# A change to a kernel

A Trainium2 kernel in Tile for eight cores. Each change is traced through the code before it is run; then its result is given, and at the end why.

## The inputs

From the reference program:

~~~python
D_MODEL = 1024
BATCH = 1
SEQ = 1024
DEPTH = 2
GRID_W = 64
N_HEADS = 16
N_KV_HEADS = 4
HEAD_DIM = D_MODEL // N_HEADS
GROUP = N_HEADS // N_KV_HEADS
Q_BLOCK = 128
ROPE_THETA = 10000.0
ATTN_QKV = N_HEADS * HEAD_DIM + 2 * N_KV_HEADS * HEAD_DIM
GLA_HEADS = 4
GLA_DK = D_MODEL // 2 // GLA_HEADS
GLA_DV = D_MODEL // GLA_HEADS
GLA_QK = GLA_HEADS * GLA_DK
GLA_V = GLA_HEADS * GLA_DV
GATE_RANK = 16
GATE_TAU = 16.0
GLA_CHUNK = 64
GLA_IN = 2 * GLA_QK + 2 * GLA_V + 2 * GATE_RANK
D_FF = 4 * D_MODEL
N_MIXERS = 2
N_ATTN = (DEPTH + 1) // 2
N_GLA = DEPTH // 2
EPS = 1e-6
kernel_name = 'hybrid_gqa_axialrope_bigla_sqrelu'
_drawn_inputs = setup_float32
def setup_float32(seed: int = 0) -> dict:
    key = jax.random.key(0)
    ks = jax.random.split(key, 16)
    nrm = lambda k, shape, fan_in: jax.random.normal(k, shape, jnp.float32) * (fan_in ** -0.5)
    gain = lambda k, shape: 1.0 + 0.05 * jax.random.normal(k, shape, jnp.float32)
    return {
        'x': jax.random.normal(ks[0], (BATCH, SEQ, D_MODEL), jnp.float32),
        'norm_mix': gain(ks[1], (DEPTH, D_MODEL)),
        'norm_mlp': gain(ks[2], (DEPTH, D_MODEL)),
        'attn_w_qkv': nrm(ks[3], (N_ATTN, D_MODEL, ATTN_QKV), D_MODEL),
        'attn_q_norm': gain(ks[4], (N_ATTN, HEAD_DIM)),
        'attn_k_norm': gain(ks[5], (N_ATTN, HEAD_DIM)),
        'attn_w_o': nrm(ks[6], (N_ATTN, N_HEADS * HEAD_DIM, D_MODEL), N_HEADS * HEAD_DIM),
        'gla_w_in': nrm(ks[7], (N_GLA, D_MODEL, GLA_IN), D_MODEL),
        'gla_w_gate_up': nrm(ks[8], (N_GLA, 2, GATE_RANK, GLA_QK), GATE_RANK),
        'gla_b_gate': 0.1 * jax.random.normal(ks[9], (N_GLA, 2, GLA_QK), jnp.float32),
        'gla_out_norm': gain(ks[10], (N_GLA, GLA_DV)),
        'gla_w_o': nrm(ks[11], (N_GLA, GLA_V, D_MODEL), GLA_V),
        'mlp_w_in': nrm(ks[12], (DEPTH, D_MODEL, D_FF), D_MODEL),
        'mlp_w_out': nrm(ks[13], (DEPTH, D_FF, D_MODEL), D_FF),
        'final_norm': gain(ks[14], (D_MODEL,)),
    }
def setup_float32(seed=0):
    import zlib
    import numpy as np
    out = dict(_drawn_inputs(seed))
    spreads = {}
    factors = {'attn_q_norm': 8.0, 'attn_k_norm': 8.0, 'gla_b_gate': 3.001, 'gla_out_norm': 2.938}
    for name, (base, spread) in spreads.items():
        noise = np.random.default_rng([zlib.crc32(name.encode()), seed]).standard_normal(out[name].shape)
        drawn = base * np.exp(spread * noise) if base else spread * noise
        out[name] = __import__('jax').numpy.asarray(drawn.astype(out[name].dtype))
    for name, factor in factors.items():
        out[name] = (out[name] * factor).astype(out[name].dtype)
    return out
def setup_inputs():
    return {k: jnp.asarray(v).astype(jnp.bfloat16) for k, v in setup_float32(0).items()}
~~~

## The kernel

This version passes the check below. Parts that the changes do not touch are left out, as marked.

~~~python
import numpy as np
import ml_dtypes
from concourse import mybir, bass
from concourse.libnrt import PhysicalAddress, get_dma_mask_from_physical, logical_to_physical_core_id
AF = mybir.ActivationFunctionType
OP = mybir.AluOpType
AX = mybir.AxisListType
ET = mybir.EngineType
F32 = mybir.dt.float32
BF = mybir.dt.bfloat16
F16 = mybir.dt.float16
GROUPS = [list(range(8))]
EPS = 1e-6
NBF = ml_dtypes.bfloat16
def input_shard_spec():
    return {"x": (None, ("core_a", "core_b", "hbm"), None), "mlp_w_in": (None, None, "hbm"),
            "mlp_w_out": (None, "hbm", None)}
OCOLS = [(0, 512), (512, 768), (768, 1024)]
def _peers(arm):
    me = arm.logical % 8
    base = arm.logical - me
    out = []
    for r in range(8):
        ph = logical_to_physical_core_id(base + r, arm.node_id_4, trn_type="TRN2")
        out.append((r, PhysicalAddress.from_phys(ph), get_dma_mask_from_physical(arm.pa.phys, ph)))
    return me, out
def _tables():
# ... lines 28 to 31 left out
    for d in range(128):
        e = d + 16 if (d % 32) < 16 else d - 16
        perm[e, d] = 1.0
        sgn[d] = -1.0 if (d % 32) < 16 else 1.0
    blk = np.zeros((128, 128), np.float32)
    blk[:64, :64] = 1 / 64
# ... lines 38 to 42 left out
    for c in range(8):
        pos = c * 128 + np.arange(128)
        p = np.where(isrow[:, None], (pos // 64)[None, :], (pos % 64)[None, :]).astype(np.float32)
        ang = (p * inv[d % 16][:, None]).astype(np.float32)
        rope[c, :, :128] = np.cos(ang)
        rope[c, :, 128:] = -np.sin(ang) * sgn[:, None]
    t["rope"] = rope.reshape(1024, 256)
    e64 = np.zeros((128, 128), np.float32)
# ... lines 51 to 53 left out
    t["c16"] = np.concatenate([eye, perm, e64, e0, eye * (-1 / 64)], axis=1).astype(np.float16)
    j = np.arange(128)[:, None]
    c = np.arange(128)[None, :]
    same = (j // 64) == (c // 64)
    s = 1 / 16
# ... lines 59 to 70 left out
    ).astype(NBF)
    t["mask"] = np.concatenate([(j <= c), (j >= c)], axis=1).astype(NBF)
    m = np.zeros((8, 8, 8, 2), np.float32)
    for me in range(8):
# ... lines 75 to 84 left out
def kernel(tc, ins, outs):
    nc = tc.nc
    V, S, T, G = nc.vector, nc.scalar, nc.tensor, nc.gpsimd
# ... lines 88 to 91 left out
    wp = tc.alloc_tile_pool(name="wp", bufs=12)
    cp = tc.alloc_tile_pool(name="cp", bufs=1)
    pp = tc.alloc_tile_pool(name="pp", bufs=1, space=bass.MemoryType.PSUM)
    ppa = tc.alloc_tile_pool(name="ppa", bufs=1, space=bass.MemoryType.PSUM)
    def psA(dt=F32, shape=(128, 1024)):
        return ppa.tile(list(shape), dt, tag="A", name="psA", bufs=2)
    def psB(dt=F32, shape=(128, 512)):
        return pp.tile(list(shape), dt, tag="B", name="psB", bufs=4)
    def ct(shape, dt, name, bufs=1):
        return cp.tile(list(shape), dt, name=name, tag=name, bufs=bufs)
    wdma = []
    gates = {}
    DEPTH = 2
    def after(i, j):
        tc.add_manual_dep(i, j.name, mybir.DependencyInfo(mybir.DependencyClass.Sync, mybir.DependencyReason.DATA),
                          reason="order")
    def behind(i, j):
        tc.add_manual_dep(i, j.name, mybir.DependencyInfo(mybir.DependencyClass.NoSync, mybir.DependencyReason.DATA),
                          reason="order")
    def load_w(src):
        t = wp.tile([128, 4096], BF, tag="w", name="w")
        a, n = src.shape[1], src.shape[2]
        v = t[:, : a * n].rearrange("p (a n) -> p a n", a=a)
        i = nc.sync.dma_start(out=v, in_=src).ins
        if len(wdma) >= DEPTH:
            after(i, wdma[-DEPTH])
        if len(wdma) in gates:
            after(i, gates.pop(len(wdma)))
        wdma.append(i)
        return v
    def bc(ap, n):
        return ap.unsqueeze(1).to_broadcast([128, n, ap.shape[-1]])
    ap_ = tc.alloc_tile_pool(name="ap", bufs=1)
    def at(shape, dt, name, bufs=1):
        return ap_.tile(list(shape), dt, name=name, tag=name, bufs=bufs)
# ... lines 127 to 150 left out
    nc.sync.dma_start(out=gst2[:, :], in_=ins["norm_mlp"].rearrange("l (k p) -> (l k) p", p=128))
    ident = cbf[:, 0:128]
    blk64 = cbf[:, 128:256]
    onesm = cbf[:, 256:384]
# ... lines 155 to 161 left out
    V.memset(epsT[:], EPS)
    def rsqrt(dst, src, tmp, scale=1.0):
        S.activation(tmp, src, AF.Ln, bias=epsT[0:src.shape[0]], scale=scale)
        S.activation(dst, tmp, AF.Exp, scale=-0.5)
    def norm_bc(sq, ps, name):
        for k in range(8):
            T.matmul(ps[:, 0:128], lhsT=onesm, rhs=sq[:, k, :], start=(k == 0), stop=(k == 7))
        tmp = ct([128, 128], F32, "rtmp")
        r = ct([128, 128], F32, name)
        rsqrt(r[:], ps[:, 0:128], tmp[:])
        return r
# ... lines 173 to 175 left out
    def token_scale():
        f = sqx[:].rearrange("p k t -> p (k t)")
        S.activation(f[:, 0:512], xin[:, 0:512], AF.Square, accum_out=ss[:, 0:1])
        V.scalar_tensor_tensor(f[:, 512:1024], xin[:, 512:1024], 1.0, xin[:, 512:1024], OP.mult, OP.mult,
                               accum_out=ss[:, 1:2])
        V.tensor_scalar(ss[:, 1:2], ss[:, 1:2], 1.0 / 1024, EPS, OP.mult, OP.add)
        S.activation(ss[:, 3:4], ss[:, 0:1], AF.Ln, bias=ss[:, 1:2], scale=1.0 / 1024)
        S.activation(ss[:, 2:3], ss[:, 3:4], AF.Exp, scale=-0.5)
        V.tensor_scalar(dg[:], ident, ss[:, 2:3], None, OP.mult)
    def scaled(hg, src, g):
        for k in range(8):
            G.tensor_scalar(hg[:, k, :], src[:, k, :], g[:, k:k + 1], 0.0, OP.mult, OP.add)
    def outp(acc, w2, src, k0, k1):
        if k1 < 8:
            order = [(d, k) for k in range(k0, k1) for d in range(8)]
        else:
            order = [(d, k) for d in range(8) for k in range(k0, k1)]
        for d, k in order:
            T.matmul(acc[d // 4][:, d % 4, :], lhsT=w2[d // 4][:, k, (d % 4) * 128:(d % 4 + 1) * 128], rhs=src[:, k, :],
                     start=(k == 0 and d % 4 == 0), stop=(k == 7 and d % 4 == 3))
    def residual(acc, hprev, hg, g, hname, halves=False):
        xg = ct([128, 8, 128], BF, "xg")
        h = ct([128, 8, 128], F32, hname)
        sq = ct([128, 8, 128], BF, "sq")
        def gained(ks):
            for k in ks:
                V.scalar_tensor_tensor(xg[:, k, :], acc[k // 4][:, k % 4, :], g[:, k:k + 1], hg[:, k, :],
                                       OP.mult, OP.add)
        if not halves:
            gained(range(8))
        for i in range(2):
            if halves:
                gained(range(i * 4, i * 4 + 4))
            V.tensor_add(h[:, i * 4:i * 4 + 4, :], acc[i][:], hprev[:, i * 4:i * 4 + 4, :])
            S.activation(sq[:, i * 4:i * 4 + 4, :], h[:, i * 4:i * 4 + 4, :], AF.Square)
        return xg, h, sq
# ... lines 212 to 225 left out
    vall_ = at([128, 8, 260], F16, "vall_")
    def gain_cols(dst, src, n):
        gps = psB()
        T.matmul(gps[:, 0:n], lhsT=src, rhs=ident[0:n, 0:n], start=True, stop=True)
        V.tensor_copy(dst, gps[:, 0:n])
    warm = at([128, 512], BF, "warm")
    V.memset(warm[:], 1.0)
    def warmup(n):
        wps = psA()
        for i in range(n):
            T.matmul(wps[:, 0:512], lhsT=warm[:, 0:128], rhs=warm[:], start=True, stop=True)
    ENG = {ET.PE, ET.DVE, ET.Activation, ET.Pool}
# ... lines 238 to 240 left out
    for g in range(4):
        lo = 64 if g % 2 == 0 else 0
        (V if g < 3 else G).memset(qa[g][lo:lo + 64, :, :], 0.0)
    for i in range(2):
        G.memset(mz[i][:], 0.0)
    def kzero(g):
        lo = 64 if g % 2 == 0 else 0
        G.memset(kaug[g][lo:lo + 64, :], 0.0)
        G.memset(kaug[g][lo:lo + 1, :], 64.0)
# ... lines 250 to 253 left out
    V.memset(dtab[:], 0.0)
    def touch(eng, rs, ss):
        if id(eng) not in pids:
            pids[id(eng)] = eng.partition_id()
        pid = pids[id(eng)]
        ec = 0 if eng is V else 8 if eng is S else 16
        for r in ss:
            dsel[id(eng), r] = nc.s_assert_within((pid + (7 - r)) >> 3, 0, 1)
        for r in rs:
            d = dirs[id(eng), r] = nc.s_assert_within((pid + (8 - r)) >> 3, 0, 1)
            (eng.copy if eng is S else eng.tensor_copy)(dcp[:, ec + r:ec + r + 1], dtab[:, bass.ds(d, 1)])
    warmup(8)
    token_scale()
    gain_cols(gT[:, 0:16], gst[:, :], 16)
    gain_cols(gq[:], qkn[:, :], 2)
    for k0, k1 in ((5, 8), (0, 4), (4, 5)):
        xps = psB(F32, (128, 4, 128))
        n = k1 - k0
        for k in range(k0, k1):
            T.matmul(xps[:, k - k0, :], lhsT=xin[:, k * 128:(k + 1) * 128], rhs=dg[:], start=True, stop=True)
        if k0 < 5:
            V.tensor_mul(xnT[:, k0:k1, :], xps[:, 0:n, :],
                         gmix[0][:, k0:k1].unsqueeze(2).to_broadcast([128, n, 128]))
        else:
            for k in range(k0, k1):
                S.activation(xnT[:, k, :], xps[:, k - k0, :], AF.Copy, scale=gmix[0][:, k:k + 1])
    warmup(3)
    def gain_tabs(i):
        V.tensor_scalar(rt[:, i, 0, :], rope[:, 0:128], gq[:, i:i + 1], None, OP.mult)
        V.tensor_scalar(rt[:, i, 1, :], rope[:, 128:256], gq[:, i:i + 1], None, OP.mult)
    def x_transp(ks):
        for k in ks:
            tp = psB(BF, (128, 2, 128))
            for kk in range(2):
                T.transpose(tp[:, kk, :], xin[:, (k + kk) * 128:(k + kk + 1) * 128], ident)
            S.copy(xT[:, k:k + 2, :], tp[:])
    v3 = lambda a: a.rearrange("p (n t) -> p n t", t=128)
    def rope_sq(P, w):
        sq = at([128, 512], BF, "rsq", 2)
        S.activation(sq[:, :w], P, AF.Square)
        return sq
    def rope_ab(P, n, which):
        ab = at([128, 2, 512], F16, "rab", 2)
        for u in range(2):
            V.tensor_mul(v3(ab[:, u, :n * 128]), v3(P), bc(rt[:, which, u, :], n))
        return ab
    def rope_ms(ms, sq, w):
        T.matmul(ms, lhsT=blk64, rhs=sq[:, :w], start=True, stop=True)
    def rope_rot(rot, ab, w):
        T.matmul(rot, lhsT=ident16, rhs=ab[:, 0, :w], start=True, stop=False)
        T.matmul(rot, lhsT=perm16, rhs=ab[:, 1, :w], start=False, stop=True)
    def rope_r(ms, w):
        tmp = at([128, 512], F32, "rtm", 2)
        rr = at([128, 512], F32, "rrr", 2)
        rsqrt(rr[:, :w], ms, tmp[:, :w])
        return rr
    def fill(n):
        f = psB()
        for _ in range(n):
            T.matmul(f[:], lhsT=warm[:, 0:128], rhs=warm[:], start=True, stop=True)
    def kmm(j):
        for k in range(8):
            T.matmul(kps[:, j, :], lhsT=w_k_[:, k, j * 128:(j + 1) * 128], rhs=xnT[:, k, :],
                     start=(k == 0), stop=(k == 7))
    def vmm(k0, k1):
        for k in range(k0, k1):
            T.matmul(vps_[:], lhsT=xnT[:, k, :], rhs=w_v_[:, k, :], start=(k == 0), stop=(k == 7))
    qp, qsq, qab, qms, qrot, qrr = ([None] * 4 for _ in range(6))
    def q_mm(g, k0=0, k1=8):
        if k0 == 0:
            qp[g] = psB(F32, (128, 4, 128))
        for k in range(k0, k1):
            for i in range(2):
                c = i * 128
                T.matmul(qp[g][:, i, :], lhsT=wq0[g][:, k, c:c + 128], rhs=xnT[:, k, :],
                         start=(k == 0 and i == 0), stop=(k == 7 and i == 1))
    def q_ab(g):
        f = qp[g][:, 0:2, :].rearrange("p i t -> p (i t)")
        qsq[g] = rope_sq(f, 256)
        qab[g] = rope_ab(f, 2, 0)
    def q_ms(g, split=False):
        if split:
            qms[g], qrot[g] = psB()[:, 0:256], psB()[:, 0:256]
        else:
            f = qp[g][:].rearrange("p i t -> p (i t)")
            qms[g], qrot[g] = f[:, 256:512], f[:, 0:256]
        rope_ms(qms[g], qsq[g], 256)
    def q_rr(g):
        qrr[g] = rope_r(qms[g], 256)
    def q_rot(g):
        rope_rot(qrot[g], qab[g], 256)
    def q_out(g):
        p0 = 64 * (g % 2)
        for u in range(2):
            a = slice(64 * u, 64 * u + 64)
            V.tensor_mul(qa[g][p0:p0 + 64, u:u + 3:2, :], v3(qrot[g][a, :]), v3(qrr[g][a, 0:256]))
    def kall(g, r0, r1):
        j = g // 2
        return kall_[:, r0:r1, j * 128:(j + 1) * 128]
    def kcopy(g):
        lo = 0 if g % 2 == 0 else 64
        G.tensor_copy(kaug[g][lo:lo + 64, :].rearrange("p (r t) -> p r t", r=8), kall(g, 0, 8)[lo:lo + 64])
    nc.sync.dma_start(out=c16[:, 256:640], in_=tabs["c16"][:, 256:640])
    gain_tabs(1)
    kps = psB(F32, (128, 2, 128))
    kmm(0)
    kmm(1)
# ... lines 361 to 364 left out
    q_mm(0, 0, 4)
    kms, krot = psB(), psB()
    rope_ms(kms[:, 0:256], ksq, 256)
    q_mm(0, 4, 8)
# ... lines 369 to 372 left out
    with tc.collective(replica_groups=GROUPS, shared_outs=[kall_[:], vall_[:]], sems=2) as cc:
        inck = cc.remote_dma_broadcast_einops(kall_[:], mine_k[:], remote_sem=cc.sems[0], repeat="R p f -> S p R f")
        vps_ = psB(F32, (128, 256))
        vmm(0, 4)
        q_ms(0, True)
# ... lines 378 to 401 left out
    def s1(g, i):
        ro = 64 if g % 2 == 0 else 0
        ps = psA()
        for hf in range(2):
            T.matmul(ps[:, hf * 512:(hf + 1) * 512], lhsT=qa[g][:, i, :], rhs=kall(g, hf * 4, hf * 4 + 4),
                     start=True, stop=True)
        V.reduce_max(mz[g % 2][:, i, ro:ro + 1], ps[:], axis=AX.X)
    def mrow(g, i0=0, i1=4):
        ro = 64 if g % 2 == 0 else 0
        mr = psB()
        for ii in range(i0, i1):
            T.matmul(mr[:, ii * 128:(ii + 1) * 128], lhsT=mz[g % 2][:, ii, :], rhs=identn,
                     start=(ii == i0), stop=(ii == i1 - 1))
        S.copy(qa[g][ro:ro + 1, i0:i1, :].rearrange("p i t -> p (i t)"), mr[ro:ro + 1, i0 * 128:i1 * 128])
    pvt = {}
    def s2(g, r, i0=0, i1=4):
        ps = psB()
        n = (i1 - i0) * 128
        T.matmul(ps[:, :n], lhsT=kaug[g][:, r * 128:(r + 1) * 128],
                 rhs=qa[g][:, i0:i1, :].rearrange("p i t -> p (i t)"), start=True, stop=True)
        pt = at([128, 4, 128], F16, "pt", 4)
        S.activation(pt[:, i0:i1, :].rearrange("p a c -> p (a c)"), ps[:, :n], AF.Exp, scale=0.125)
        return pt, i0, i1
    def pvm(g, r, job):
        pt, i0, i1 = job
        if r == 0 and i0 == 0:
            pvt[g] = psB(F32, (128, 4, 65))
        pv = pvt[g]
        va = vall_[:, r, g * 65:(g + 1) * 65]
        for i in range(i0, i1):
            T.matmul(pv[:, i, :], lhsT=pt[:, i, :], rhs=va, start=(r == 0 and i == 0), stop=(r == 7 and i == 3))
        if i1 < 4:
            return
# ... lines 435 to 439 left out
    sT = ct([128, 8, 128], F16, "sT")
    def transp(dst, src, k, idn, dt):
        tp = psB(dt, (128, 2, 128))
        for kk in range(2):
            T.transpose(tp[:, kk, :], src[:, (k + kk) * 128:(k + kk + 1) * 128], idn)
        S.copy(dst[:, k:k + 2, :], tp[:])
    def later():
        kcopy(2)
        kcopy(3)
        scaled(hgx, xT, gmlp[0])
    ppc_ = []
    def psC(dt=F32, shape=(128, 512)):
        return ppc_[0].tile(list(shape), dt, tag="C", name="psC", bufs=4)
    if True:
        pend = []
        def chunk(g, r, *hs):
            pend.append((g, r, s2(g, r, *hs)))
            if len(pend) > 2:
                pvm(*pend.pop(0))
# ... lines 459 to 501 left out
        def op1(d, k):
            T.matmul(acc[d // 4][:, d % 4, :], lhsT=w_o[d // 4][:, k, (d % 4) * 128:(d % 4 + 1) * 128],
                     rhs=sT[:, k, :], start=(k == 0 and d % 4 == 0), stop=False)
        nxt = 10
        for n in range(4, 16):
# ... lines 507 to 513 left out
            elif not ppc_:
                ppa.release()
                ppc_.append(tc.alloc_tile_pool(name="ppc", bufs=1, space=bass.MemoryType.PSUM, reuse_waits="tile"))
                acc = [psC(F32, (128, 4, 128)) for _ in range(2)]
            if n == 11:
                touch(V, range(4), (0, 1, 2, 3))
            if i == 3 and g < 3:
                mrow(g + 1)
            for r in (2 * i, 2 * i + 1):
                chunk(g, r)
                if n == 5 and r == 2:
                    q_rot(3)
                    q_out(3)
# ... lines 527 to 539 left out
        while opl:
            op1(*opl.pop(0))
        outp(acc, w_o, sT, 6, 8)
    front.__exit__(None, None, None)
    x1, h1, sq1 = residual(acc, xT, hgx, gmlp[0], "h1")
    ap_.release()
    def pair_send(dst, src):
        with tc.collective(replica_groups=GROUPS, alternate_barrier_sems=True, shared_outs=[dst], sems=1) as cc:
            for arm in tc.SwitchCoreId([ET.Pool]):
                me, ps = _peers(arm)
                r, pa, msk = ps[me ^ 1]
                trig = cc.remote_dma(dst, src, remote_sem=cc.sems[0], pid=pa.pnc, routing_id=pa.rid,
                                     dma_engine_mask=msk)
            cc.wait_inc(cc.sems[0], 16, acquire=[dst])
        return trig
    mq = tc.alloc_tile_pool(name="mq", bufs=1)
    def mt_(shape, dt, name, bufs=1):
        return mq.tile(list(shape), dt, name=name, tag=name, bufs=bufs)
    def mlp(layer, xg, h, sq, last):
# ... lines 559 to 567 left out
        def inproj(b, x, kouter=False):
            hp = psB(F32, (128, 4, 128))
            for n in range(32):
                j, k = (n % 4, n // 4) if kouter else (n // 8, n % 8)
                T.matmul(hp[:, j, :], lhsT=wi[b][:, k, j * 128:(j + 1) * 128], rhs=x[:, k, :],
                         start=(n == 0) if kouter else (k == 0), stop=(k == 7 and (j == 3 or not kouter)))
            return hp
        def outb(acc, b, hh, first, fin, tok=False):
            def one(j, d):
                if tok:
                    T.matmul(acc[d][:], lhsT=hh[:, j, :], rhs=wo[b][:, j, d * 512:(d + 1) * 512],
                             start=(first and b == 0 and j == 0), stop=(fin and b == 3 and j == 3))
                else:
                    T.matmul(acc[d // 4][:, d % 4, :], lhsT=wo[b][:, j, d * 128:(d + 1) * 128], rhs=hh[:, j, :],
                             start=(first and b == 0 and j == 0 and d % 4 == 0),
                             stop=(fin and b == 3 and j == 3 and d % 4 == 3))
            nd = 2 if tok else 8
            if b < 3:
                for j in range(4):
                    for d in range(nd):
                        one(j, d)
            else:
                for d in range(nd):
                    for j in range(4):
                        one(j, d)
        def evac(b, hp):
            t = mt_([128, 4, 128], BF, "mt", 2)
            V.scalar_tensor_tensor(t[:], hp[:], 0.0, bc(r[:], 4), OP.max, OP.mult)
            hh = mt_([128, 4, 128], BF, "mo", 4)
            S.activation(hh[:], t[:], AF.Square)
            return hh
        def evac_p(hp):
            t = mt_([128, 4, 128], BF, "mt", 2)
            S.activation(t[:], hp[:], AF.Relu)
            hh = mt_([128, 4, 128], BF, "mp", 3)
            V.tensor_mul(hh[:], t[:], t[:])
            return hh
        own = [inproj(0, xg, True), inproj(1, xg)]
        nps = psB()
        r = norm_bc(sq, nps, "rm")
        r2 = mt_([128, 128], F32, "r2m")
# ... lines 609 to 624 left out
        if last:
            hb = ct([128, 8, 128], BF, "xin")
            V.tensor_mul(rcs[:], rcv[:].rearrange("p (n t) -> p n t", t=128), bc(r2[:], 8))
            V.tensor_add(hb[:], h[:], rcs[:])
            acc = [psC(F32, (128, 512)) for _ in range(3)]
            def ocols(d, b0, b1):
                c0, c1 = OCOLS[d]
                for b in range(b0, b1):
                    for j in range(4):
                        T.matmul(acc[d][:, 0:c1 - c0], lhsT=own[b][:, j, :], rhs=wo[b][:, j, c0:c1],
                                 start=(b == 0 and j == 0), stop=False)
            def hcols(d):
                c0, c1 = OCOLS[d]
                for k in range(c0 // 128, c1 // 128):
                    T.matmul(acc[d][:, k * 128 - c0:k * 128 - c0 + 128], lhsT=hb[:, k, :], rhs=ident,
                             start=False, stop=(k == c1 // 128 - 1))
            ocols(0, 0, 4)
# ... lines 642 to 646 left out
            hcols(2)
        else:
            acc = [psC(F32, shape) for _ in range(2)]
            for b in range(3):
                outb(acc, b, own[b], True, False)
            V.tensor_mul(rcs[:], rcv[:].rearrange("p (n t) -> p n t", t=128), bc(r2[:], 8))
            V.tensor_add(h[:], h[:], rcs[:])
            outb(acc, 3, own[3], True, True)
        return acc
    PE_ORDER = tc.manual_schedule(engines={mybir.EngineType.PE})
    hg1 = ct([128, 8, 128], F32, "hg1")
    with PE_ORDER:
        acc = mlp(0, x1, h1, sq1, False)
    scaled(hg1, h1, gmix[1])
    gp = tc.alloc_tile_pool(name="gp", bufs=1)
    def gt(shape, dt, name, bufs=1, tag=None):
        return gp.tile(list(shape), dt, name=name, tag=tag or name, bufs=bufs)
    def g2k(shape, dt, name):
        return gt(shape, dt, name, 4, "t2k")
    gw = ins["gla_w_in"][0].rearrange("(k p) n -> p k n", p=128)
    def late_load(out, in_):
        after(nc.sync.dma_start(out=out, in_=in_).ins, wdma[-4])
    late_load(cbf[:, 384:1152], tabs["cbf"][:, 384:1152])
    wz = gt([128, 8, 64], BF, "wz")
    G.memset(wz[:], 0.0)
    for i in range(2):
        late_load(wz[:, :, i * 32:i * 32 + 16], gw[:, :, 3072 + i * 16:3088 + i * 16])
    wg = gt([64, 2, 2, 256], BF, "wg")
    G.memset(wg[:], 0.0)
    for i in range(2):
        late_load(wg[i * 32:i * 32 + 16, :, i, :], ins["gla_w_gate_up"][0, i].rearrange("p (a c) -> p a c", a=2))
        late_load(wg[i * 32 + 16:i * 32 + 17, :, i, :],
                  ins["gla_b_gate"][0, i:i + 1, :].rearrange("p (a c) -> p a c", a=2))
    mask = gt([128, 2, 128], BF, "mask")
    late_load(mask[:].rearrange("p a b -> p (a b)"), tabs["mask"][:, :])
    segt = gt([128, 136], F32, "segt")
    segm = segt[:, 0:128].rearrange("p (a b) -> p a b", a=8)
    late_load(segt[:], tabs["segm"][bass.ds(pid_sp * 128, 128), :])
    gout = gt([2, 128], BF, "gout")
    goT = gt([128, 2], F32, "goT")
    late_load(gout[:], ins["gla_out_norm"][0].rearrange("(a b) -> a b", b=128))
    gfin = gt([128, 1024], BF, "gfin")
# ... lines 689 to 691 left out
    def proj_tok(ps, w, k0=0, k1=8):
        for k in range(k0, k1):
            T.matmul(ps, lhsT=x2[:, k, :], rhs=w[:, k, :], start=(k == 0), stop=(k == 7))
    def mm_t(w, ps, h0, h1):
        for h in range(h0, h1):
            for k in range(8):
                T.matmul(ps[:, h, :], lhsT=w[:, k, h * 128:(h + 1) * 128], rhs=x2[:, k, :],
                         start=(k == 0), stop=(k == 7))
# ... lines 700 to 702 left out
    w_qg = load_w(gw[:, :, 0:512])
    w_go = [load_w(ins["gla_w_o"][0].rearrange("(k p) n -> p k n", p=128)[:, :, t * 512:(t + 1) * 512]) for t in range(2)]
    dE = gt([128, 2, 4, 256], F32, "dE")
    dN = gt([128, 2, 4, 128], F32, "dN")
    ltot = gt([128, 2, 4], F32, "ltot")
    kseg = gt([128, 2, 512], BF, "kseg")
    lg = gt([128, 2, 512], BF, "lg")
    vb = gt([128, 1024], BF, "vb")
    st = gt([128, 2, 1024], BF, "st")
    kr = gt([128, 4, 128], F32, "kr")
    qr = gt([128, 4, 128], F32, "qr")
    hg2 = ct([128, 8, 128], F32, "hg")
    rtk = gt([128, 1], F32, "rtk")
    rtkt = gt([128, 1], F32, "rtkt")
    lall = gt([128, 8, 8], F32, "lall")
    def ring(name):
        return wp.tile([128, 4096], BF, tag="w", name=name)
    st8 = [ring("st8")[:].rearrange("p (r f) -> p r f", r=8) for _ in range(2)]
    land = [ring("land")[:].rearrange("p (r f) -> p r f", r=8) for _ in range(2)]
    AB = [(0, 64), (64, 128)]
    qe = gt([128, 2, 4, 128], BF, "qe")
    ke = gt([128, 2, 4, 128], BF, "ke")
    kb = gt([128, 512], F16, "kb", 1, "kx")
    id16 = gt([128, 128], F16, "id16")
    G.tensor_copy(id16[:], ident)
    qs = gt([128, 8, 128], BF, "qs")
    wx = gt([128, 8, 4, 16], F32, "wx")
    ws = gt([128, 8, 4], F32, "ws")
    wse = gt([128, 8, 4], F32, "wse")
    qx = [[gt([128, 2, 128], BF, "qx%d_%d" % (s, hp)) for hp in range(2)] for s in range(8)]
    ort = gt([128, 4], F32, "ort")
    oss = gt([128, 4], F32, "oss")
    orr = gt([128, 4], F32, "orr")
    sTb = ct([128, 8, 128], BF, "sT")
    with tc.manual_schedule(engines={ET.PE, ET.DVE, ET.Activation, ET.Pool}):
        x2, h2, sq2 = residual(acc, h1, hg1, gmix[1], "h2", True)
        scaled(hg2, h2, gmlp[1])
        kp = psB()
        proj_tok(kp[:], w_k)
        zp = psB()
        for k in range(8):
            T.matmul(zp[0:64, 0:128], lhsT=wz[:, k, :], rhs=x2[:, k, :], start=(k == 0), stop=(k == 7))
        vps = [None, None]
        vps[0] = psB()
        gps = psB()
        T.matmul(gps[:, 0:2], lhsT=gout[:, :], rhs=ident[0:2, 0:2], start=True, stop=True)
        V.tensor_copy(goT[:], gps[:, 0:2])
        proj_tok(vps[0][:], w_v[0], 0, 1)
        r2 = norm_bc(sq2, psC(), "r2")
        rps = psC()
        for k in range(8):
            T.matmul(rps[:, 0:1], lhsT=sq2[:, k, :], rhs=onesm[:, 0:1], start=(k == 0), stop=(k == 7))
        rsqrt(rtk[:], rps[:, 0:1], rtkt[:])
        for i in range(2):
            V.tensor_mul(zT[i * 32:i * 32 + 16, :], zp[i * 32:i * 32 + 16, 0:128], r2[i * 32:i * 32 + 16, :])
        proj_tok(vps[0][:], w_v[0], 1, 6)
        hc = [slice(0, 256), slice(256, 512)]
        lps = [psC(F32, (128, 2, 256)) for _ in range(2)]
        for hp in range(2):
            T.matmul(lps[hp][:], lhsT=zT[:], rhs=wg[:, hp], start=True, stop=True)
        S.activation(kb[:], kp[:], AF.Copy, scale=rtk[:])
        la = [g2k([128, 2, 256], F32, "la") for _ in range(2)]
        S.activation(la[0][:], lps[0][:], AF.Abs)
        V.tensor_scalar(la[1][:], lps[1][:], -1.0, None, OP.mult)
        V.tensor_tensor(la[1][:], la[1][:], lps[1][:], OP.max)
        for i in range(2):
            S.activation(la[i][:], la[i][:], AF.Exp, scale=-1.0)
            S.activation(la[i][:], la[i][:], AF.Ln, bias=1.0)
        proj_tok(vps[0][:], w_v[0], 6, 8)
        V.tensor_scalar(vb[:, 0:512], vps[0][:], rtk[:], None, OP.mult)
        qps = psB(F32, (128, 4, 128))
        mm_t(w_qg, qps, 0, 4)
        V.scalar_tensor_tensor(lg[:, :, hc[0]], lps[0][:], 0.0, la[0][:], OP.min, OP.subtract)
        V.scalar_tensor_tensor(qr[:], qps[:], 128 ** -0.5, bc(r2[:], 4), OP.mult, OP.mult)
        V.scalar_tensor_tensor(lg[:, :, hc[1]], lps[1][:], 0.0, la[1][:], OP.min, OP.subtract)
        vps[1] = psB()
        kep = [psC(F32, (128, 2, 256)) for _ in range(2)]
        kE = [g2k([128, 2, 256], F32, "kE") for _ in range(2)]
        for hp in range(2):
            for i in range(2):
                T.matmul(kep[hp][:, i, :], lhsT=tsm[i], rhs=lg[:, i, hc[hp]], start=(i == 0), stop=(i == 1))
            S.activation(kE[hp][:], kep[hp][:], AF.Exp)
            if hp == 0:
                ktp = psB(F16, (128, 4, 128))
                for h in range(4):
                    T.transpose(ktp[:, h, :], kb[:, h * 128:(h + 1) * 128], id16[:])
                S.copy(kr[:], ktp[:])
                proj_tok(vps[1][:], w_v[1], 0, 4)
        tot = psC()
        for i in range(2):
            c0 = 255 if i == 0 else 192
            for h in range(4):
                T.matmul(tot[:, i * 4 + h:i * 4 + h + 1], lhsT=lg[:, i, h * 128:(h + 1) * 128],
                         rhs=tmat[i][:, c0:c0 + 1], start=(i == 0 and h == 0), stop=(i == 1 and h == 3))
        def ksegm(hp):
            V.scalar_tensor_tensor(kseg[:, :, hc[hp]], bc(kp[:, hc[hp]], 2), rtk[:], kE[hp][:], OP.mult, OP.mult)
        ksegm(0)
        V.tensor_copy(ltot[:].rearrange("p a b -> p (a b)"), tot[:, 0:8])
        ksegm(1)
        bps = {}
        kx = gt([128, 2, 4, 128], BF, "kx")
        def bdecay(i, fill=None):
            for hp in range(2):
                if hp and fill:
                    fill()
                bp = psC(F32, (128, 2, 256))
                for h in range(2):
                    hh = hp * 2 + h
                    T.matmul(bp[:, h, :], lhsT=lg[:, i, hh * 128:(hh + 1) * 128], rhs=tmat[i],
                             start=(h == 0), stop=(h == 1))
                bps[i, hp] = bp
        def bexp_e(i, hp):
            S.activation(dE[:, i, hp * 2:hp * 2 + 2], bps[i, hp][:], AF.Exp)
        def bexp_n(i):
            for hp in range(2):
                S.activation(dN[:, i, hp * 2:hp * 2 + 2], bps[i, hp][:, :, 0:128], AF.Exp, scale=-1.0)
        def states(hp):
            for i in range(2):
                sp_ = psB(F32, (128, 2, 256))
                for h in range(2):
                    hh = hp * 2 + h
                    T.matmul(sp_[:, h, :], lhsT=kseg[:, i, hh * 128:(hh + 1) * 128], rhs=vb[:, hh * 256:(hh + 1) * 256],
                             start=(h == 0), stop=(h == 1))
                f = sp_[:].rearrange("p h v -> p (h v)")
                (V.tensor_copy if i == 0 else S.copy)(st[:, i, hp * 512:(hp + 1) * 512], f)
        def spread(hp):
            for r in range(8):
                eng = S if r > 6 - hp else G if r > 4 and not hp else V
                (eng.copy if eng is S else eng.tensor_copy)(
                    st8[hp][:, r, :], st[:, bass.ds(dirs[id(eng), r], 1), hp * 512:(hp + 1) * 512].rearrange("p a f -> p (a f)"))
        def q_e(i, hp):
            c = slice(hp * 2, hp * 2 + 2)
            V.tensor_mul(qe[:, i, c], qr[:, c], dE[:, i, c, 0:128])
        def q_f(i, c0, c1):
            b0, b1 = AB[1 - i]
            V.tensor_mul(qs[:, (1 - i) * 4 + c0:(1 - i) * 4 + c1, b0:b1], qr[:, c0:c1, b0:b1], dE[:, i, c0:c1, 192:256])
        def q_c(i):
            a0, a1 = AB[i]
            V.tensor_copy(qs[:, (1 - i) * 4:(2 - i) * 4, a0:a1], qe[:, i, :, a0:a1])
        def k_x(i, c0, c1):
            a0, a1 = AB[i]
            G.tensor_mul(kx[:, i, c0:c1, a0:a1], kr[:, c0:c1, a0:a1], dE[:, i, c0:c1, 128:192])
        def k_e(i):
            G.tensor_mul(ke[:, i], kr[:], dN[:, i])
        def k_c(i):
            b0, b1 = AB[1 - i]
            V.tensor_copy(kx[:, i, :, b0:b1], ke[:, i, :, b0:b1])
        ips = [None, None]
        def intra_mm(i):
            ps = ips[i] = psB(F32, (128, 4, 128))
            (a0, a1), (b0, b1) = AB if i == 0 else AB[::-1]
            for h in range(4):
                T.matmul(ps[:, h, a0:a1], lhsT=ke[:, i, h, :], rhs=qe[:, i, h, a0:a1], start=(h == 0), stop=False)
                T.matmul(ps[:, h, b0:b1], lhsT=kx[:, i, h, :], rhs=qe[:, i, h, b0:b1], start=False, stop=(h == 3))
        def qsel(s, hp, eng):
            off = dsel[id(eng), s] * 4
            if eng is S:
                for h in range(hp * 2, hp * 2 + 2):
                    S.activation(qx[s][hp][:, h % 2, :], qs[:, bass.ds(off + h, 1), :].rearrange("p a t -> p (a t)"),
                                 AF.Copy, scale=wse[:, s, h:h + 1])
            else:
                eng.tensor_mul(qx[s][hp][:], qs[:, bass.ds(off + hp * 2, 2), :],
                               wse[:, s, hp * 2:hp * 2 + 2].unsqueeze(2).to_broadcast([128, 2, 128]))
        bdecay(0)
        with tc.collective(replica_groups=GROUPS, shared_outs=[lall[:], land[0], land[1]], sems=3) as cc:
            inc0 = cc.remote_dma_broadcast_einops(lall[:], ltot[:].rearrange("p a b -> p (a b)"), remote_sem=cc.sems[0],
                                                  repeat="R p f -> S p R f")
            S.activation(dE[:, 0, 0:2], bps[0, 0][:], AF.Exp)
            k_x(0, 0, 2)
            states(0)
            S.activation(dE[:, 0, 2:4], bps[0, 1][:], AF.Exp)
            proj_tok(vps[1][:], w_v[1], 4, 8)
            S.activation(vb[:, 512:1024], vps[1][:], AF.Copy, scale=rtk[:])
            spread(0)
            k_x(0, 2, 4)
            q_e(0, 0)
            q_f(0, 0, 2)
            q_e(0, 1)
            inc1 = cc.remote_dma_broadcast_einops(land[0], st8[0], remote_sem=cc.sems[1], rearrange="R P S F -> S P R F")
            bexp_n(0)
            rpp = [psC() for _ in range(2)]
            proj_tok(rpp[0][:], w_r[0], 0, 3)
            cc.wait_inc(cc.sems[0], inc0, acquire=[lall[:]])
            l16 = lall[:].rearrange("p r (d h) -> p h (r d)", h=4)
            G.tensor_mul(wx[:], segm.unsqueeze(2).to_broadcast([128, 8, 4, 16]),
                         l16.unsqueeze(1).to_broadcast([128, 8, 4, 16]))
            states(1)
            q_f(0, 2, 4)
            q_c(0)
            k_e(0)
            bdecay(1, lambda: proj_tok(rpp[0][:], w_r[0], 3, 8))
            bexp_e(1, 0)
            spread(1)
            bexp_e(1, 1)
            bexp_n(1)
            k_x(1, 0, 4)
            inc2 = cc.remote_dma_broadcast_einops(land[1], st8[1], remote_sem=cc.sems[2], rearrange="R P S F -> S P R F")
            gates[len(wdma)] = cc.last_trigger.ins
            V.tensor_reduce(ws[:], wx[:], axis=AX.X, op=OP.add)
            V.tensor_add(ws[:], ws[:], segt[:, 128:136].unsqueeze(2).to_broadcast([128, 8, 4]))
            S.activation(wse[:], ws[:], AF.Exp)
            proj_tok(rpp[1][:], w_r[1])
            sil = g2k([128, 1024], BF, "sil")
            q_e(1, 0)
            q_e(1, 1)
            q_f(1, 0, 4)
            q_c(1)
            k_c(0)
            am = [gt([128, 4, 128], BF, "am%d" % i, tag=("wz", "am1")[i]) for i in range(2)]
            intra_mm(0)
            S.preload_act_table_set("silu_and_others")
            for t in range(2):
                S.activation(sil[:, t * 512:(t + 1) * 512], rpp[t][:], AF.Silu, scale=rtk[:])
            k_e(1)
            for s in (0, 1, 2, 3):
                qsel(s, 0, V)
            qsel(5, 0, S)
            S.preload_act_table_set("natural_log_exp_and_others")
            k_c(1)
            qsel(7, 0, V)
            for s, hp in ((4, 0), (6, 0), (4, 1), (5, 1), (6, 1)):
                qsel(s, hp, G)
            cc.wait_inc(cc.sems[1], inc1, acquire=[land[0]])
            cc.wait_inc(cc.sems[2], inc2, acquire=[land[1]])
        ops = [psB(F32, (128, 2, 256)) for _ in range(2)]
        ob = g2k([128, 1024], BF, "ob")
        def inter(hp, *slots):
            for s in slots:
                for h in range(2):
                    T.matmul(ops[hp][:, h, :], lhsT=qx[s][hp][:, h, :], rhs=land[hp][:, s, h * 256:(h + 1) * 256],
                             start=(s == 0 and h == 0), stop=False)
        def fin_mm(hp):
            op = ops[hp]
            for h in range(2):
                hh = hp * 2 + h
                T.matmul(op[:, h, :], lhsT=am[0][:, hh, :], rhs=vb[:, hh * 256:(hh + 1) * 256],
                         start=False, stop=(h == 1))
        def fin_norm(hp):
            op = ops[hp]
            for h in range(2):
                hh = hp * 2 + h
                osq = gt([128, 256], BF, "osq", 2)
                S.activation(osq[:], op[:, h, :], AF.Square, accum_out=oss[:, hh:hh + 1])
            c = slice(hp * 2, hp * 2 + 2)
            rsqrt(orr[:, c], oss[:, c], ort[:, c], scale=1.0 / 256)
        def fin_out(hp):
            op = ops[hp]
            for h in range(2):
                hh = hp * 2 + h
                V.scalar_tensor_tensor(ob[:, hh * 256:(hh + 1) * 256], op[:, h, :], orr[:, hh:hh + 1],
                                       sil[:, hh * 256:(hh + 1) * 256], OP.mult, OP.mult)
        def o_transp(hp):
            for j in range(2):
                tp = psB(BF, (128, 2, 128))
                for kk in range(2):
                    k = hp * 4 + 2 * kk + j
                    T.transpose(tp[:, kk, :], ob[:, k * 128:(k + 1) * 128], ident)
                dst = sTb[:, hp * 4 + j:hp * 4 + j + 3:2, :]
                if j == 0 and hp:
                    S.activation(dst, tp[:], AF.Copy, scale=goT[:, j:j + 1])
                else:
                    V.tensor_scalar(dst, tp[:], goT[:, j:j + 1], None, OP.mult)
        inter(0, 0, 1, 2, 3)
        intra_mm(1)
        inter(0, 4, 7, 5, 6)
        for i in range(2):
            V.tensor_mul(am[i][:], ips[i][:], bc(mask[:, i, :], 4))
        V.tensor_add(am[0][:], am[0][:], am[1][:])
        for s in (0, 1, 2, 3, 7):
            qsel(s, 1, V)
        fin_mm(0)
        fin_norm(0)
        fin_out(0)
        inter(1, 0, 4, 1, 5, 2, 6, 3, 7)
        fin_mm(1)
        acc = [psC(F32, (128, 4, 128)) for _ in range(2)]
        fin_norm(1)
        o_transp(0)
        fin_out(1)
        outp(acc, w_go, sTb, 0, 1)
        outp(acc, w_go, sTb, 2, 3)
        outp(acc, w_go, sTb, 1, 2)
        o_transp(1)
        outp(acc, w_go, sTb, 3, 4)
        outp(acc, w_go, sTb, 4, 8)
    x3, h3, sq3 = residual(acc, h2, hg2, gmlp[1], "h1")
    pid3 = nc.partition_id(engines=[ET.SP, ET.Activation, ET.Pool])
    with tc.manual_schedule(engines={mybir.EngineType.PE}):
        fin = mlp(1, x3, h3, sq3, True)
    fss = gt([128, 3], F32, "fss")
    fs1 = gt([128, 1], F32, "fs1")
    frt = gt([128, 1], F32, "frt")
    fr = gt([128, 1], F32, "fr")
    fo = g2k([128, 1024], BF, "fo")
    fg = [g2k([128, 512], F32, "fg") for _ in range(2)]
    fgc = [fg[0][:], fg[1][:, 0:256], fg[1][:, 256:512]]
    with tc.manual_schedule(engines={ET.DVE, ET.Activation}):
        for t in range(3):
            c0, c1 = OCOLS[t]
            fsq = gt([128, 512], BF, "fsq", 1)
            S.activation(fsq[:, 0:c1 - c0], fin[t][:, 0:c1 - c0], AF.Square, accum_out=fss[:, t:t + 1])
            if t == 1:
                V.tensor_add(fs1[:], fss[:, 0:1], fss[:, 1:2])
                V.tensor_scalar(fs1[:], fs1[:], 1.0 / 1024, EPS, OP.mult, OP.add)
            V.tensor_mul(fgc[t], fin[t][:, 0:c1 - c0], gfin[:, c0:c1])
        S.activation(frt[:], fss[:, 2:3], AF.Ln, bias=fs1[:], scale=1.0 / 1024)
        S.activation(fr[:], frt[:], AF.Exp, scale=-0.5)
        S.activation(fo[:, 0:384], fg[0][:, 0:384], AF.Copy, scale=fr[:])
        V.tensor_scalar(fo[:, 384:512], fg[0][:, 384:512], fr[:], None, OP.mult)
        V.tensor_scalar(fo[:, 512:1024], fg[1][:], fr[:], None, OP.mult)
    fin8 = [ring("fin8")[:].rearrange("p (r f) -> p r f", r=4) for _ in range(2)]
    with tc.collective(replica_groups=GROUPS, shared_outs=fin8, sems=7) as cc:
        for arm in tc.SwitchCoreId([mybir.EngineType.Pool]):
            me, ps = _peers(arm)
            r, pa, msk = ps[0]
            if me:
                cc.remote_dma(fin8[me // 4][:, me % 4, :], fo[:], remote_sem=cc.sems[me - 1],
                              pid=pa.pnc, routing_id=pa.rid, dma_engine_mask=msk)
            else:
                cc.wait_entry_barrier(synchronizes=fin8)
                for r in range(1, 8):
                    cc.wait_inc(cc.sems[r - 1], 16 if r < 4 else 8, acquire=[fin8[r // 4][:, r % 4, :]])
    with tc.If(pid3 == 0):
        for eng, rs in ((nc.sync, (0, 1, 4, 7)), (S, (5, 3)), (G, (2, 6))):
            for r in rs:
                eng.dma_start(out=out[0, r * 128:(r + 1) * 128, :], in_=fin8[r // 4][:, r % 4, :] if r else fo[:])
    gp.release()
    mq.release()
    ppc.release()
    pp.release()
    cp.release()
    wp.release()
~~~

## The check

Each version is built for the chip and then run in the instruction-level simulator with its race detector on. The run must end, and the outputs must be finite and agree with the reference within bounds. A version can fail by a data race, a semaphore race, a deadlock, NaN or inf, wrong values, a read of memory that it has not written, or a refusal by the build. The simulator fills memory that was never written with NaN and refuses most reads of bytes that still belong to an earlier tile. Tile gives a tile its slot at its first write; tiles of one tag take their slots in the order in which the code first writes them, while other ready work may be reordered; a deadlock over slots is found when the kernel is built. The race detector takes semaphore waits and drains, with what follows from them, as order. Queue order serves between TensorE's matmuls and transposes, except in the row-tile case below; on another engine it does not order a compute instruction's write after an earlier compute instruction's read, whatever the distance. It also counts as data races, when nothing orders them, two engines on one PSUM bank and 32-partition quadrant, reads included; two matmuls from different row tiles of one tiling mode into one bank and quadrant; and two Pool instructions in which different Q7 cores both read or both write the same 16 partitions, the cores being counted from each operand's start partition. A wait on an engine's compute instruction covers its earlier compute instructions. Most reads of SBUF or PSUM bytes last written under another tensor's name are refused, padding included.

## Change 1, to the kernel above

~~~diff
--- before.py
+++ after.py
@@ -908,7 +908,7 @@
             q_f(1, 0, 4)
             q_c(1)
             k_c(0)
-            am = [gt([128, 4, 128], BF, "am%d" % i, tag=("wz", "am1")[i]) for i in range(2)]
+            am = [[gt([128, 2, 128], BF, "am%d%d" % (i, hp)) for i in range(2)] for hp in range(2)]
             intra_mm(0)
             S.preload_act_table_set("silu_and_others")
             for t in range(2):
@@ -935,7 +935,7 @@
             op = ops[hp]
             for h in range(2):
                 hh = hp * 2 + h
-                T.matmul(op[:, h, :], lhsT=am[0][:, hh, :], rhs=vb[:, hh * 256:(hh + 1) * 256],
+                T.matmul(op[:, h, :], lhsT=am[hp][0][:, h, :], rhs=vb[:, hh * 256:(hh + 1) * 256],
                          start=False, stop=(h == 1))
         def fin_norm(hp):
             op = ops[hp]
@@ -951,23 +951,26 @@
                 hh = hp * 2 + h
                 V.scalar_tensor_tensor(ob[:, hh * 256:(hh + 1) * 256], op[:, h, :], orr[:, hh:hh + 1],
                                        sil[:, hh * 256:(hh + 1) * 256], OP.mult, OP.mult)
-        def o_transp(hp):
+        def o_transp(hp, h, eng):
+            tp = psB(BF, (128, 2, 128))
             for j in range(2):
-                tp = psB(BF, (128, 2, 128))
-                for kk in range(2):
-                    k = hp * 4 + 2 * kk + j
-                    T.transpose(tp[:, kk, :], ob[:, k * 128:(k + 1) * 128], ident)
-                dst = sTb[:, hp * 4 + j:hp * 4 + j + 3:2, :]
-                if j == 0 and hp:
-                    S.activation(dst, tp[:], AF.Copy, scale=goT[:, j:j + 1])
+                k = hp * 4 + 2 * h + j
+                T.transpose(tp[:, j, :], ob[:, k * 128:(k + 1) * 128], ident)
+            for j in range(2):
+                dst = sTb[:, hp * 4 + 2 * h + j, :]
+                if eng is S:
+                    S.activation(dst, tp[:, j, :], AF.Copy, scale=goT[:, j:j + 1])
                 else:
-                    V.tensor_scalar(dst, tp[:], goT[:, j:j + 1], None, OP.mult)
+                    V.tensor_scalar(dst, tp[:, j, :], goT[:, j:j + 1], None, OP.mult)
         inter(0, 0, 1, 2, 3)
         intra_mm(1)
         inter(0, 4, 7, 5, 6)
-        for i in range(2):
-            V.tensor_mul(am[i][:], ips[i][:], bc(mask[:, i, :], 4))
-        V.tensor_add(am[0][:], am[0][:], am[1][:])
+        def amask(hp, eng):
+            for i in range(2):
+                eng.tensor_mul(am[hp][i][:], ips[i][:, hp * 2:hp * 2 + 2, :], bc(mask[:, i, :], 2))
+            eng.tensor_add(am[hp][0][:], am[hp][0][:], am[hp][1][:])
+        amask(0, V)
+        amask(1, G)
         for s in (0, 1, 2, 3, 7):
             qsel(s, 1, V)
         fin_mm(0)
@@ -976,14 +979,13 @@
         inter(1, 0, 4, 1, 5, 2, 6, 3, 7)
         fin_mm(1)
         acc = [psC(F32, (128, 4, 128)) for _ in range(2)]
+        o_transp(0, 0, S)
+        o_transp(0, 1, V)
         fin_norm(1)
-        o_transp(0)
         fin_out(1)
-        outp(acc, w_go, sTb, 0, 1)
-        outp(acc, w_go, sTb, 2, 3)
-        outp(acc, w_go, sTb, 1, 2)
-        o_transp(1)
-        outp(acc, w_go, sTb, 3, 4)
+        outp(acc, w_go, sTb, 0, 4)
+        o_transp(1, 0, S)
+        o_transp(1, 1, V)
         outp(acc, w_go, sTb, 4, 8)
     x3, h3, sq3 = residual(acc, h2, hg2, gmlp[1], "h1")
     pid3 = nc.partition_id(engines=[ET.SP, ET.Activation, ET.Pool])
~~~

### Trace

1. The diff, hunk by hunk.
   - Hunk 1: `am` goes from two `[128, 4, 128]` BF tiles, tags "wz" and "am1", to four `[128, 2, 128]` BF tiles, tags "am00", "am10", "am01" and "am11", indexed `am[hp][i]`.
   - Hunk 2: `fin_mm` takes `am[hp][0][:, h, :]` as its stationary operand.
   - Hunk 3: `o_transp(hp, h, eng)` allocates one psB tile, makes two transposes of neighbouring blocks, and makes two copies on `eng` into `sTb`.
   - Hunk 3, continued: the mask multiply becomes `amask(hp, eng)`, called as `amask(0, V)` and `amask(1, G)`. It reads the PSUM tiles `ips[i]` and the SBUF tile `mask`.
   - Hunk 4: the calls of `o_transp` and `outp` are reordered, with `outp` over k 0..4 and then 4..8.

2. Hunk 1, names and space. Each new tile is 2 * 128 * 2 = 512 bytes per partition, so four take 2048. Before, `am[0]` used the slot of `wz` (8 * 64 * 2 = 1024 bytes, which remains allocated) and `am[1]` took 1024 of its own. The growth is 1024 bytes in `gp`. The total cannot be formed, since pool parts are left out. The list is built with `hp` outside and `i` inside, so `am[1][0]` is tag "am01" and `am[0][1]` is "am10". All four names are distinct, and each tag has one tile.

3. Who writes the new tiles before they are read? `eng.tensor_mul(am[hp][i][:], ...)` writes both tiles of a `hp` in full, and the add then reads both and writes `am[hp][0]` in place. `fin_mm(hp)` reads only `am[hp][0]`. No byte is read unwritten.

4. Hunk 2, indices. For hp = 1, h = 0: the old code read `am[0][:, 2, :]`, and the new code reads `am[1][0][:, 0, :]`, filled from `ips[i][:, 2:4, :]` at position 0. That is head 2. For hp = 0, h = 1 it is head 1 both ways. `vb` is still indexed by `hh`. The values agree.

5. Hunk 3, `amask(0, V)`. For i = 0 the operands are out `am[0][0]` in SBUF, in0 `ips[0][:, 0:2, :]` in PSUM fp32, and in1 the mask broadcast `[128, 2, 128]` in SBUF. VectorE may take one tensor input from PSUM, and there is just one. The shapes are all `[128, 2, 128]`. The add has only SBUF inputs. This call is legal.

6. Hunk 3, `amask(1, G)`. Here `eng` is `nc.gpsimd`, from `V, S, T, G = nc.vector, nc.scalar, nc.tensor, nc.gpsimd`. The first instruction is `G.tensor_mul(am[1][0][:], ips[0][:, 2:4, :], bc(mask[:, 0, :], 2))`. Where does `ips[0]` live? `intra_mm` does `ps = ips[i] = psB(F32, (128, 4, 128))`, and `psB` returns `pp.tile(...)`, where `pp` is allocated with `space=bass.MemoryType.PSUM`. The operand is therefore a PSUM address, given explicitly to the Pool engine; it is not an `nc.any` operation that could be routed elsewhere. The Trainium skill's PSUM page states that GpSimd has no PSUM read or write port at all, and that any GpSimd operation with a PSUM operand fails the compiler back end's verifier.

7. Is there a copy to SBUF between, or a branch that keeps the call from being issued? `ips` is set only in `intra_mm`, and no line rebinds it to an SBUF tile. `amask(1, G)` is plain Python, called unconditionally in the `manual_schedule` block. Both trips, i = 0 and i = 1, read PSUM. The other printed GpSimd operations, such as `G.tensor_mul(ke[:, i], kr[:], dN[:, i])` and the `qsel` calls on G, use SBUF tiles only: `kr` is copied out of `ktp` by `S.copy` first. So nothing moves this access out of PSUM, and the suspicion stands as a fault at build time.

8. Hunk 3, `o_transp`, indices. For (0, 0): k = 0 and 1, into `sTb[:, 0, :]` and `sTb[:, 1, :]`. For (0, 1): k = 2 and 3. For (1, 1): k = 6 and 7. The destination index equals k, and the gain column is j = k % 2, matching the old `hp * 4 + j : ... : 2` layout. Each transposed run is 128 BF elements at unit step, starting at byte 0 or 256 of the tile, so every pair is an aligned word. `eng is S` picks the activation with a pointer scale; otherwise VectorE makes the copy. Both engines may read PSUM, and each `tp` is read by one engine only.

9. Slots of tag "B", four in all. The tiles from `intra_mm(0)` on, in write order: `ips[0]`, `ops[0]`, `ips[1]`, `ops[1]`, then four `tp` tiles, the same number as before. The first `tp` needs a slot back. `ips[0]` is released after the `amask` readers, and none of these waits for a `tp`. Next, `ops[0]` is released after `fin_out(0)` on VectorE, which stands ahead of `o_transp(0, 1, V)` in that queue. No cycle appears among the printed lines.

10. Order across engines for hunk 4. ScalarE now meets `o_transp(0, 0, S)` before `fin_norm(1)`. It waits for transposes that follow `fin_mm(1)` on TensorE and need `fin_out(0)` on VectorE, which needs `fin_norm(0)`, earlier on ScalarE. None of these depends on `fin_norm(1)`. VectorE's `fin_out(1)` comes after its own two copies and waits on `fin_norm(1)`. The chain is acyclic.

11. `outp` flags. `outp(acc, w_go, sTb, 0, 4)` has k1 < 8, so k is the outer loop. At k = 0, `start` is true for d = 0 and d = 4, the first matmul in each acc bank. d = 1, 2 and 3 then find clear bits and overwrite, and k = 1..3 accumulate. `outp(4, 8)` continues without `start` and stops at k = 7 with d = 3 and 7. The sum is complete over k 0..7.

12. Weighing. Indices, accumulation, slot release and engine order hold on the printed lines. The one fault is the GpSimd read of `ips[0]` and `ips[1]` in `amask(1, G)`, which depends on no schedule and precedes any run. The forecast is that the builder refuses the kernel for an operand that the engine cannot reach.

Verdict before the run: the build refuses it (chance of passing: 2 in 100).

### Result

The version was refused by the build.

~~~text
ValueError: I-3200 (InstTensorTensor): ins[0], tensor 'psB_3140', is in PSUM, which the Pool engine (nc.gpsimd) cannot read or write, and the compiler refuses it. Issue this instruction on nc.vector or nc.scalar, or give it a tensor in SBUF
~~~

## Trying a fix

Step 6 found this fault: ins[0] of I-3200, tensor 'psB_3140', is an `ips[i]` slice given to nc.gpsimd by `amask(1, G)`. The multiplies need an engine with a PSUM port; VectorE keeps their form. The add has only SBUF operands and can stay on Pool.

~~~diff
--- before.py
+++ after.py
@@ -968,5 +968,5 @@
         def amask(hp, eng):
             for i in range(2):
-                eng.tensor_mul(am[hp][i][:], ips[i][:, hp * 2:hp * 2 + 2, :], bc(mask[:, i, :], 2))
+                V.tensor_mul(am[hp][i][:], ips[i][:, hp * 2:hp * 2 + 2, :], bc(mask[:, i, :], 2))
             eng.tensor_add(am[hp][0][:], am[hp][0][:], am[hp][1][:])
         amask(0, V)
~~~

Every printed read of `ips` is now on VectorE, and Pool's add reads and writes `am[1]` in SBUF only. `fin_mm(1)` waits for that add, which waits for no later matmul, so no cycle arises. What remains is whatever the refusal hid: 1024 more bytes per partition in `gp`, and the new order of transposes and copies over four tag "B" slots. Both look sound, though the space total rests on left-out lines. Chance of passing: 91 in 100.

The patched version passed the check.

The run confirms that the refusal is gone and that no second fault lay behind it in the check; the patched version was not run on a chip. The patch cures the fault and adds no order of its own beyond putting the two multiplies of `amask(1, G)` on VectorE. It gives up that part of the move to GpSimd and keeps the add there.

## Why change 1 failed

The deciding rule is in the message and also in the Trainium skill's PSUM page: GpSimd can neither read nor write PSUM. In the kernel before the change the same multiply was `V.tensor_mul(am[i][:], ips[i][:], bc(mask[:, i, :], 4))`, fixed on VectorE, which may read PSUM; no parameter could carry it to another engine.

On a chip. The build refuses this version, so no program exists and nothing reaches a chip.

The trace in hindsight. The forecast was right, and by the right cause: step 6 decided it, following `eng` to `nc.gpsimd` and `ips[0]` to the PSUM pool, and step 7 showed that nothing rebinds `ips`.

The refusal settles nothing about steps 8 to 11. The pass of the patched version, with the change's `o_transp` and `outp` calls unaltered, supports them in the simulator. It also shows that the 1024 bytes of growth counted in step 2 fit, although step 2 could not form the total.

To carry over. When a change turns a fixed engine into a parameter or moves work to GpSimd, follow every operand of each instruction to its pool: a tile from a PSUM pool cannot be an operand there.
